# A change to a kernel

A Trainium2 kernel in raw Bass. Each change is traced through the code before it is run; then its result is given, and at the end why.

## The inputs

From the reference program:

~~~python
D_MODEL = 1024
BATCH = 1
SEQ = 256
DEPTH = 1
D_MIX = D_MODEL
SC_WIDTH = D_MIX // 4
SC_GROUPS = 4
SC_KERNEL = 3
GDN_WIDTH = D_MIX // 2
GDN_HEADS = 4
GDN_HEAD_DIM = GDN_WIDTH // GDN_HEADS
GDN_CONV = 4
GDN_CHUNK = 64
SB_WIDTH = D_MIX - SC_WIDTH - GDN_WIDTH
SB_HEADS = 4
SB_HEAD_DIM = SB_WIDTH // SB_HEADS
SB_BLOCK = 128
D_FF = 256 * ((8 * D_MODEL // 3 + 255) // 256)
FFN_CONV = 3
NORM_EPS = 1e-6
SPLIT_SIZES = (SC_WIDTH, SC_WIDTH, SC_WIDTH,
               GDN_WIDTH, GDN_WIDTH, GDN_WIDTH, GDN_WIDTH, GDN_HEADS, GDN_HEADS,
               SB_WIDTH, SB_WIDTH, SB_WIDTH)
D_IN_PROJ = 3 * SC_WIDTH + 4 * GDN_WIDTH + 2 * GDN_HEADS + 3 * SB_WIDTH
HEAD_DIM = 64
N_DIFF_HEADS = D_MODEL // 256
DIFF_WIDTH = N_DIFF_HEADS * 2 * HEAD_DIM
N_NAT_HEADS = D_MODEL // 128
NAT_WIDTH = N_NAT_HEADS * HEAD_DIM
MIX_WIDTH = DIFF_WIDTH + NAT_WIDTH
GRID_W = 64
NAT_KH_MAX = 8
NAT_KW = 16
Q_BLOCK = 128
N_EXPERTS = 32
TOP_K = 4
D_FF_EXPERT = D_MODEL
MOE_BLOCK = 128
def setup_inputs(seed=0):
    out = dict(first_inputs(seed))
    for name, value in second_inputs(seed + 1).items():
        if name != "x":
            out[name + "_2"] = value
    return out
def setup_inputs(seed=0):
    import zlib
    import numpy as np
    out = dict(_drawn_inputs(seed))
    spreads = {}
    factors = {'g_post_mix_2': 2.681,
     'lam_k2_2': 8.0,
     'g_subln_2': 2.942,
     'nat_rpb_2': 5.052,
     'g_post_ffn_2': 8.0,
     'b1_2': 8.0,
     'b2_2': 8.0}
    for name, (base, spread) in spreads.items():
        noise = np.random.default_rng([zlib.crc32(name.encode()), seed]).standard_normal(out[name].shape)
        drawn = base * np.exp(spread * noise) if base else spread * noise
        out[name] = __import__('jax').numpy.asarray(drawn.astype(out[name].dtype))
    for name, factor in factors.items():
        out[name] = (out[name] * factor).astype(out[name].dtype)
    return out
~~~

## The kernel

This version passes the check below. Parts that the changes do not touch are left out, as marked.

~~~python
from contextlib import ExitStack
import numpy as np
import concourse.bass as bass
from concourse import mybir
F32 = mybir.dt.float32
I32 = mybir.dt.int32
BF16 = mybir.dt.bfloat16
F32R = mybir.dt.float32r
ALU = mybir.AluOpType
ACT = mybir.ActivationFunctionType
AX_X = mybir.AxisListType.X
P = 128
D = 1024
L = 256
# ... lines 15 to 21 left out
NE = 32
TOPK = 4
CAP = 32
# ... lines 25 to 38 left out
NPMAX = 64
CO, _at = {}, 0
for _n, _w in (("ident", P), ("ones", P), ("slot", P), ("before", P), ("count", NPMAX),
# ... lines 42 to 54 left out
def first_block_and_moe(nc, consts, vecs, stream, bada, rows, natb, w1, w2, b1, b2, x, out):
    ctx = ExitStack()
    with ctx:
# ... lines 58 to 62 left out
        flat = ctx.enter_context(nc.psum_tensor("acc", [P, 8 * 512], F32))
        sems = {}
        def S(name):
            if name not in sems:
                sems[name] = ctx.enter_context(nc.semaphore(name))
            return sems[name]
# ... lines 69 to 91 left out
        def bank(b, n=1):
# ... lines 93 to 114 left out
        ident, ones, before, after = const("ident"), const("ones"), const("before"), const("after")
# ... lines 116 to 200 left out
        RM, PMT, GTT = temp(NPMAX), temp(256), temp(256)
        MAXPASS = L // CAP
# ... lines 203 to 207 left out
        AT, YS, GS, XG = temp(256), temp(256), temp(256), three(temp(256), 2)
        SG, SGT = three(temp(256), T), temp(256)
        PP, GP = three(temp(T * NPMAX), T), three(temp(T * NPMAX), T)
        OH, OHB = at(A8_AT, NPMAX), at(A8_AT + NPMAX, CAP // 2).bitcast(BF16)
        SEL = three(at(A8_AT + NPMAX + CAP // 2, T * CAP), T)
        passes = ctx.enter_context(nc.sbuf_tensor("passes", [1, 72 + 2 * NE], I32))
        H2R = XN
        LP, STACK, GATE4 = XN[:, 0, 0:256], AT[:, 0:NE], three(GS, T)
# ... lines 216 to 247 left out
        def _(sp):
# ... lines 249 to 309 left out
            def expert_in_turn(i, n):
                return sp.value_load(passes[0:1, bass.ds(72 + ESTEP * i + n // 6, 1)], min_val=0, max_val=NE - 1)
            def last_pass(i, n):
                return sp.value_load(passes[0:1, bass.ds(72 + NE + ESTEP * i + n // 6, 1)], min_val=0, max_val=NPMAX - 1)
# ... lines 314 to 338 left out
        def pe_norm(i):
            pe = nc.tensor
            pe.wait_ge(S("xn"), T * i)
            for k in range(KC):
                for t in range(T):
                    o = 512 * (k // 2) + 256 * (k % 2) + 128 * t
                    last = nc.tensor.transpose(flat[:, o:o + 128], XN[:, t, 128 * k:128 * k + 128], ident)
# ... lines 346 to 373 left out
        def split_columns(i, slot, hi, regions, norm=None, past_up=None):
            first = [len(regions) == 2 or j % 2 == 0 for j in range(len(regions))]
# ... lines 376 to 382 left out
            for j, (o, cols, t) in enumerate(regions):
                for k in range(KC):
                    if norm is not None and j == 0 and k % 2 == 0:
                        nc.tensor.wait_ge(S("x_split"), 4 * (norm - 1) + (X_ORDER if norm == 3 else IN_ORDER)[k // 2] + 1)
                    one(o, cols, t, wh, xh, start=(k == 0 and first[j]), stop=False, skip_group_check=True)
# ... lines 388 to 396 left out
        def in_regions(j):
            made = []
            for g in (2 * j, 2 * j + 1):
                a0 = 256 * (g % 2)
                for c in range(2):
                    o = flat[:, 512 * (g % 4) + 256 * c:512 * (g % 4) + 256 * c + 256]
                    if g in (8, 9, 10):
                        made.append((o, slice(a0, a0 + 256), c))
                    else:
                        made.append((o, slice(a0 + 128 * c, a0 + 128 * c + 128), None))
            return made
# ... lines 408 to 444 left out
        def _(pe):
            mm = nc.tensor.matmul
            def keep_busy(b, n, width):
                for _ in range(n):
                    mm(flat[:, 512 * b:512 * b + width], ident, at(CST, width), start=True, stop=True)
# ... lines 450 to 489 left out
            for m in range(M8):
                t, h = divmod(m, NH)
                last = nc.tensor.transpose(flat[:, 3072 + 128 * m:3072 + 128 * m + 128],
                                           KT[:, L * h + P * t:L * h + P * t + P], ident)
# ... lines 494 to 496 left out
            for m in range(M8):
                for b in range(2):
                    r, c = tile(b, m)
                    last = mm(flat[r, 2048 + GCH * m:2048 + GCH * m + GCH], XIT[r, c], ident[r, r], start=True, stop=True)
# ... lines 501 to 544 left out
            for m in range(M8):
                t, h = divmod(m, NH)
                last = nc.tensor.transpose(flat[:, 3072 + 128 * m:3072 + 128 * m + 128],
                                           VT[:, L * h + P * t:L * h + P * t + P], ident)
# ... lines 549 to 667 left out
            def turn_gated(t):
                pe.wait_ge(S("og"), t + 1)
                for h in range(NH):
                    last = nc.tensor.transpose(flat[:, 1024 + 512 * t + 128 * h:1024 + 512 * t + 128 * h + 128],
                                               OG[:, 512 * t + 128 * h:512 * t + 128 * h + 128], ident)
# ... lines 673 to 682 left out
            def picks(g, b):
                for k in range(4):
                    last = mm(flat[:, 512 * b + 4 * k:512 * b + 4 * k + 4], MODR[g][:, 128 * k:128 * k + 128], ident[:, 0:128:32],
                              start=True, stop=True)
                return last
            def gate_rows(i, b):
                for h in range(2):
                    q = 2 * i + h
                    last = mm(bank(b + h), ident[:, 32 * q:32 * q + 1].broadcast_to([P, P]), MODR[1 + i], start=True, stop=True)
# ... lines 692 to 789 left out
            def in2_regions(j):
                made = []
                for g in (2 * j, 2 * j + 1):
                    b, a0 = 4 + g % 3, 256 * (g % 2)
                    if j in (2, 5):
                        made.append((g, bank(b), slice(0, 512), g % 2, True, True))
                    else:
                        made += [(g, flat[:, 512 * b + 256 * c:512 * b + 256 * c + 256], slice(a0 + 128 * c, a0 + 128 * c + 128),
                                  None, c == 0, c == 1) for c in range(2)]
                return made
# ... lines 800 to 842 left out
            def turn(v):
# ... lines 844 to 846 left out
                for kt in range(T):
                    for qt in range(T):
                        o = 1024 + 512 * (v % 2) + 256 * kt + 128 * qt
                        last = nc.tensor.transpose(flat[:, o:o + 128],
                                                   PA[v % 2][:, 256 * qt + 128 * kt:256 * qt + 128 * kt + 128], ident)
# ... lines 852 to 862 left out
            def diff_turned():
                pe.wait_ge(*step("d_scaled"))
                for v in range(NH):
                    for qt in range(T):
                        o = (3584, 2048)[v // 2] + 256 * (v % 2) + 128 * qt
                        last = nc.tensor.transpose(flat[:, o:o + 128], DO[:, 256 * v + 128 * qt:256 * v + 128 * qt + 128], ident)
# ... lines 869 to 965 left out
            for k in range(4):
                nc.tensor.transpose(flat[:, 128 * k:128 * k + 128], HT[:, k, 0:128], ident)
# ... lines 968 to 972 left out
            for k in range(4, KC):
                last = nc.tensor.transpose(flat[:, 128 * k:128 * k + 128], HT[:, k, 0:128], ident)
# ... lines 975 to 980 left out
            for t in range(T):
                mm(flat[0:32, 3136:3137], MASK[:, t, :], ones[:, 0:1], start=(t == 0), stop=(t == T - 1))
            for t in range(T):
                last = mm(flat[0:32, 3137:3137 + NE], ones[:, 0:32], MASK[:, t, :], start=(t == 0), stop=(t == T - 1))
            last.then_inc(*signal("pos"))
            for k in range(KC):
                last = nc.tensor.transpose(flat[:, 1024 + 128 * k:1024 + 128 * k + 128], HT[:, k, 128:256], ident)
            last.then_inc(S("h2r"), 1)
            pe.wait_ge(*step("cnr"))
            mm(flat[0:32, 2560:2592], POS[0:32].broadcast_to([32, 32]), ident[0:32, 0:32], start=True, stop=True)
            mm(flat[0:32, 2592:2624], CNR[0:32].broadcast_to([32, 32]), ident[0:32, 0:32], start=True, stop=True)\
              .then_inc(*signal("posrow"))
            pe.wait_ge(S("gate"), 2)
            for t in range(T):
                o = 3584 + 128 * t
                nc.tensor.transpose(flat[0:32, o:o + 128], PM[:, t, :], ident)
                last = mm(flat[:, o + 256:o + 384], GATE4[:, t, :], ident, start=True, stop=True)
            last.then_inc(*signal("pmt"))
            pe.wait_ge(*step("perm"))
            mm(flat[0:1, 2624:2656], CCE[0:32], PERM[0:32], start=True, stop=True)
            mm(flat[0:1, 2656:2688], CNR[0:32], PERM[0:32], start=True, stop=True)
            mm(flat[0:1, 2688:2720], const("rank")[0:32, NE + 1:NE + 2], PERM[0:32], start=True, stop=True)
            mm(flat[0:1, 2720:2721], CNR[0:32], ones[0:32, 0:1], start=True, stop=True).then_inc(*signal("cum"))
            pe.wait_ge(*step("pmt_in"))
            pe.wait_ge(S("oh"), 2)
            for t in range(T):
                o = 2048 + NPMAX * t
                mm(flat[:, o:o + NPMAX], PMT[0:32, 128 * t:128 * t + 128], OH[0:32], start=True, stop=False)
                last = mm(flat[:, o:o + NPMAX], ones[0:32, :], RM[0:32], start=False, stop=True)
            last.then_inc(*signal("pp"))
            for t in range(T):
                o = 3584 + NPMAX * t
                last = mm(flat[:, o:o + NPMAX], GTT[0:32, 128 * t:128 * t + 128], OH[0:32], start=True, stop=True)
            last.then_inc(*signal("gp"))
            def gather():
                for t in range(T):
                    for q in range(4):
                        last = mm(flat[32 * q:32 * q + 32, 3072:3328], SEL[:, t, :], H2R[:, t, 256 * q:256 * q + 256],
                                  start=(t == 0), stop=(t == T - 1))
                last.then_inc(S("g"), 1)
            def gather_transpose():
                for b in range(2):
                    last = nc.tensor.transpose(flat[:, 3584 + 128 * b:3584 + 128 * b + 128], GS[:, 128 * b:128 * b + 128], ident)
                last.then_inc(S("h"), 1)
            def scatter(turn, signal):
                for q, t in ((0, turn), (2, turn), (1, 1 - turn), (3, 1 - turn)):
                    r = slice(32 * q, 32 * q + 32)
                    o = 1024 * t + 256 * q
                    last = mm(flat[:, o:o + 256], SGT[r, 128 * t:128 * t + 128], YS[r, :], start=False, stop=False,
                              skip_group_check=True)
                last.then_inc(S(signal), 1)
            def up1(loaded):
                for kk in range(4):
                    wp = loaded(kk)
                    for b in range(2):
                        for q in range(4):
                            last = mm(flat[32 * q:32 * q + 32, 2048:2560], XG[:, b, 32 * kk:32 * kk + 32],
                                      wp[:, 2048 * b + 512 * q:2048 * b + 512 * q + 512],
                                      start=(kk == 0 and b == 0), stop=(kk == 3 and b == 1))
                        if kk == 0 and b == 0:
                            for q in range(4):
                                mm(flat[32 * q:32 * q + 32, 2048:2560], OHB[0:3 * NE, :], B1P[0:3 * NE, 512 * q:512 * q + 512],
                                   start=False, stop=False)
                    if kk < 3:
                        last.then_inc(S("wused"), 1)
                last.then_inc(S("w1"), 1)
            def down1(loaded):
                for c in range(KC):
                    if c % 4 == 0:
                        wp = loaded(4 + c // 4)
                    for q in range(4):
                        last = mm(flat[32 * q:32 * q + 32, 3072:3328],
                                  AT[:, 128 * (c % 2) + 32 * (c // 2):128 * (c % 2) + 32 * (c // 2) + 32],
                                  wp[:, 1024 * (c % 4) + 256 * q:1024 * (c % 4) + 256 * q + 256],
                                  start=(c == 0), stop=(c == KC - 1))
                    if c == 3:
                        last.then_inc(S("w2_half"), 1)
                last.then_inc(S("w2"), 1)
            def up_pass(p, loaded):
                pe.wait_ge(S("xg"), p + 1)
                pe.wait_ge(S("ohb"), p + 1)
# ... lines 1062 to 1086 stand in the diff
            pe.wait_ge(S("g_in"), 1)
            gather_transpose()
            pe.wait_ge(S("b_in"), 64)
            for q in range(4):
                t, h = divmod(q, 2)
                r = slice(32 * q, 32 * q + 32)
                mm(bank(q), GTT[r, 128 * t:128 * t + 128], B2[r, 512 * h:512 * h + 512], start=True, stop=False, skip_group_check=True)\
                  .then_inc(S("b2_in"), 1)
            pe.wait_ge(S("b1_parts"), B1PARTS)
            pe.wait_ge(*step("cum_in"))
            for j in range(NE):
                def loaded(r):
                    n = 6 * j + r
                    s = n % NSLOT
                    pe.wait_ge(S(f"slot{s}_loaded"), 16 * (slot_base[s] + n // NSLOT + 1))
                    return slot_of(n)
                first = pe.value_load(passes[0:1, j:j + 1], min_val=0, max_val=NPMAX - 1)
                turns = pe.value_load(passes[0:1, j + NE:j + NE + 1], min_val=1, max_val=L // CAP)
                with pe.Fori(0, turns) as r:
# ... lines 1106 to 1111 stand in the diff
                n[0] += 1
                ins.then_inc(S(name), 1)
                eng.wait_ge(S(name), n[0])
            return link
        def table_of(func, to=1):
            nc.scalar.activation(warm[:, to:to + 1], warm[:, 0:1], func)
        def act_square(i):
            a = nc.scalar
            for t in range(1 if i == 1 else T):
                if i == 1:
                    a.wait_ge(S("x0_in"), 16)
                else:
                    a.wait_ge(S(f"x{i}"), t + 1)
                a.activation(XN[:, t, :], X[:, t, :], ACT.Square, accum_out=ssq[:, t:t + 1]).then_inc(S("ssq"), 1)
        def act_rstd(i):
            a = nc.scalar
            act_square(i)
            a.wait_ge(S("rinv"), NORMS.index(i) + 1)
            a.activation(rstd, mean, ACT.Sqrt).then_inc(S("rstd"), 1)
            a.wait_ge(S("vec_in"), 16)
        def act_x_hi(i, scale):
            a = nc.scalar
            act_rstd(i)
            for b in range(4):
                a.wait_ge(S("xT"), 4 * (i - 1) + b + 1)
                for k in (2 * b, 2 * b + 1):
                    last = a.activation(XHI[:, k, :], flat[:, 256 * k:256 * k + 256], ACT.Copy, scale=scale[:, k:k + 1])
                last.then_inc(S("x_hi"), 1)
        def act_norm(i, scale, shift):
            a = nc.scalar
            act_rstd(i)
            for b in (1, 3):
                a.wait_ge(S("xT"), 4 * (i - 1) + b + 1)
                for k in (2 * b, 2 * b + 1):
                    last = a.activation(HT[:, k, :], flat[:, 256 * k:256 * k + 256], ACT.Identity,
                                        bias=shift[:, k:k + 1], scale=scale[:, k:k + 1])
                last.then_inc(S("hT_act"), 1)
        def w_hi(eng, i):
            n = SPLIT[i]
            slot = piece(eng, n)
            if i >= 2:
                eng.wait_ge(S("hi_used"), i - 1)
                eng.wait_ge(S("lo_ready"), i - 1)
            if eng is nc.vector:
                eng.tensor_copy(HI[i % 2], slot).then_inc(S("hi_dve"), 1)
            else:
                eng.activation(HI[i % 2], slot, ACT.Copy).then_inc(S("hi_act"), 1)
        def w_lo(i):
            v, s = nc.vector, SPLIT[i] % NSLOT1
            wait_hi(v, i)
            v.tensor_tensor(LO[s], ring[:, s, :], HI[i % 2].bitcast(F32), ALU.subtract).then_inc(S("lo_ready"), 1)
        def rows_hi(n, dst, signal):
            a = nc.scalar
            a.activation(dst, piece(a, n), ACT.Copy).then_inc(S(signal), 1)
        def rows_lo(n, hi, ready, turn, signal):
            v, s = nc.vector, n % NSLOT1
            v.wait_ge(S(ready), turn)
            v.tensor_tensor(LO[s], ring[:, s, :], hi.bitcast(F32), ALU.subtract).then_inc(S(signal), 1)
        def dve_rstd(link, i):
            v = nc.vector
            v.wait_ge(S("ssq"), SQUARES[i])
            link(v.tensor_scalar(mean, ssq[:, 0:2], 1.0 / D, EPS, ALU.mult, ALU.add))
            v.reciprocal(mean, mean).then_inc(S("rinv"), 1)
            v.wait_ge(S("rstd"), NORMS.index(i) + 1)
            for t in range(T):
                v.tensor_scalar(XN[:, t, :], X[:, t, :], rstd[:, t:t + 1], None, ALU.mult).then_inc(S("xn"), 1)
        def dve_x_lo(i, scale):
            v = nc.vector
# ... lines 1180 to 1204 left out
        def _(a):
# ... lines 1206 to 1210 left out
            f(three(HI[0], KC)[:, :, 256:512], three(piece(a, SPLIT[0]), KC)[:, :, 256:512], ACT.Copy).then_inc(S("hi0_act"), 1)
            w_hi(a, 1)
            a.wait_ge(*step("ab"))
            f(AB[0:16], flat[0:16, 2048:2304], ACT.Copy).then_inc(*signal("ab_in"))
# ... lines 1215 to 1221 left out
            def first_tap(j):
                dst = (KT, VT, QT)[j]
                for pp in range(2):
                    g = 2 * j + pp
                    a.wait_ge(S("proj"), g + 1)
                    for c in range(2):
                        ch = 2 * pp + c
                        last = f(dst[:, L * ch:L * ch + L], flat[:, 512 * (g % 4) + 256 * c:512 * (g % 4) + 256 * c + 256],
                                 ACT.Copy, scale=gconv[:, 4 * j + ch, 3:4])
                    last.then_inc(S("gconv_first"), 1)
            def copied(g, dst, func=ACT.Copy, scale=1.0):
# ... lines 1233 to 1251 left out
            for m in range(M8):
                f(KD[:, 128 * m:128 * m + 128], flat[:, 3072 + 128 * m:3072 + 128 * m + 128], ACT.Copy, scale=KDS[:, m:m + 1])
            for m in range(M8):
                last = f(VK[:, 256 * m + 128:256 * m + 256], flat[:, 3072 + 128 * m:3072 + 128 * m + 128], ACT.Copy, scale=EGC[:, m:m + 1])
# ... lines 1256 to 1259 left out
            f(XI, bank(4), ACT.Copy).then_inc(*signal("xi_in"))
# ... lines 1261 to 1263 left out
            def evacuate_y(l):
                a.wait_ge(S("y"), l)
                f(YL, bank(4), ACT.Copy).then_inc(S("yl"), 1)
# ... lines 1267 to 1275 left out
            for m in range(M8):
                last = f(VK[:, 256 * m:256 * m + 128], flat[:, 3072 + 128 * m:3072 + 128 * m + 128], ACT.Copy, scale=KNORM[:, m:m + 1])
# ... lines 1278 to 1290 left out
            f(three(U, M8), flat[:, 2048:4096].rearrange("p (m c) -> p m c", m=M8)[:, :, 0:128], ACT.Copy)
            f(three(NW, M8), flat[:, 2048:4096].rearrange("p (m c) -> p m c", m=M8)[:, :, 128:256], ACT.Copy, scale=-1.0)\
# ... lines 1293 to 1297 left out
            f(S1, bank(4), ACT.Copy).then_inc(*signal("s1"))
# ... lines 1299 to 1301 left out
            f(S2, bank(6), ACT.Copy).then_inc(*signal("s2_in"))
# ... lines 1303 to 1310 left out
            f(S3, bank(6), ACT.Copy).then_inc(*signal("s3_in"))
# ... lines 1312 to 1324 left out
            for t in range(T):
                a.wait_ge(S("y_turned"), t + 1)
                f(MO_YHI[:, 0:4, 128 * t:128 * t + 128], three(bank(2 + t), NH), ACT.Copy, scale=vec("gnorm")).then_inc(S("y_gdn_hi"), 1)
# ... lines 1328 to 1336 left out
            for hp in range(2):
                a.wait_ge(S("sb_o"), hp + 1)
                f(MO_YHI[:, 6 + hp, :], flat[:, 2048 + 512 * hp:2048 + 512 * hp + 256], ACT.Copy).then_inc(S("sb_y"), 1)
# ... lines 1340 to 1344 left out
            for j in range(PUP):
# ... lines 1346 to 1350 left out
                for c in range(4):
                    last = f(uc[:, 256 * c:256 * c + 256], flat[:, o + 256 * c:o + 256 * c + 256], ACT.Copy,
# ... lines 1353 to 1367 left out
            def projected(g):
                a.wait_ge(S("proj2"), g + 1)
                dst = (DQ, DK, DV, NQ, NK, NV)[g // 2][:, 512 * (g % 2):512 * (g % 2) + 512]
                f(dst, bank(4 + g % 3), ACT.Copy, scale=0.125 if g // 2 in (0, 3) else 1.0).then_inc(S("proj2_in"), 1)
# ... lines 1372 to 1378 left out
            def evac(v):
# ... lines 1380 to 1384 left out
                f(PT[v % 2], bank(2 + v % 2), ACT.Copy).then_inc(S("pt"), 1)
            def diff_o(v):
                a.wait_ge(S("ov"), v + 1)
                o = 3584 + 256 * (v % 2)
                f(DO[:, 256 * v:256 * v + 256], flat[:, o:o + 256], ACT.Copy)
# ... lines 1390 to 1393 left out
            def nat_y(p):
# ... lines 1395 to 1398 left out
                f(OUT_YHI[:, 4 + p, :], flat[:, o:o + 256], ACT.Copy)
                f(YN[p % 2], flat[:, o:o + 256], ACT.Copy).then_inc(S("nat_y"), 1)
# ... lines 1401 to 1429 left out
            diff_o(2)
            evac(3)
            diff_o(3)
            projected(8)
            table_of(ACT.Sqrt, 2)
            projected(9)
            a.wait_ge(*step("d_var"))
            f(DRS, DVAR, ACT.Sqrt).then_inc(*signal("d_root"))
            table_of(ACT.Exp)
            a.wait_ge(S("hi_used"), i_in2 + 5)
            a.wait_ge(S("lo_ready"), i_in2 + 5)
            rows_hi(N_OF["out", 0], OUT_HI[0], "out_w_hi0")
            probs(8)
            probs(9)
            a.wait_ge(*used(N_OF["in2", 4]))
            rows_hi(N_OF["out", 1], OUT_HI[1], "out_w_hi1")
            a.wait_ge(*step("yd_turned"))
            a.wait_ge(S("hi_used"), i_in2 + 6)
            f(OUT_YHI[:, 0:2, :], three(bank(7), 2), ACT.Copy, scale=sub8)
            f(OUT_YHI[:, 2:4, :], three(bank(4), 2), ACT.Copy, scale=sub8).then_inc(*signal("yd_hi"))
            probs(10)
            evac(4)
            projected(10)
            probs(11)
            projected(11)
            evac(5)
            probs(12)
            probs(13)
            evac(6)
            evac(7)
            nat_y(0)
            probs(14)
            probs(15)
            evac(8)
            evac(9)
            nat_y(1)
            nat_y(2)
            evac(10)
            evac(11)
            nat_y(3)
            table_of(ACT.Sqrt)
            for i in range(4):
                a.wait_ge(S("out_done"), i + 1)
                f((bank(1), bank(2), bank(3), XN[:, 1, 512:1024])[i], bank(OUT_BANKS[i]), ACT.Square, accum_out=ssq[:, i:i + 1]).then_inc(S("ssq"), 1)
            a.wait_ge(S("rinv"), NORMS.index("m") + 1)
            f(rstd, mean, ACT.Sqrt).then_inc(S("rstd"), 1)
            act_norm(4, GW2, MODC[:, 16:24])
            a.wait_ge(*step("lgp"))
            f(LP, flat[:, 2048:2304], ACT.Copy).then_inc(*signal("lgp_in"))
            table_of(ACT.Exp)
            a.wait_ge(*step("lgs"))
            f(EE, EE, ACT.Exp).then_inc(*signal("ee"))
            a.wait_ge(S("h2r"), 1)
            f(H2R[:, 0, :], bank(0, 2), ACT.Copy).then_inc(S("h2r_in"), 1)
            a.wait_ge(*step("pmt"))
            f(PMT[0:32], flat[0:32, 3584:3840], ACT.Copy)
            f(GTT, flat[:, 3840:4096], ACT.Copy).then_inc(*signal("pmt_in"))
            a.wait_ge(S("h2r"), 2)
            f(H2R[:, 1, :], bank(2, 2), ACT.Copy).then_inc(S("h2r_in"), 1)
            a.wait_ge(S("h"), 1)
            f(XG.rearrange("p a b -> p (a b)"), flat[:, 3584:3840], ACT.Copy).then_inc(S("xg"), 1)
            a.wait_ge(*step("cum_in"))
            n_passes = a.value_load(passes[0:1, 64:65], min_val=NE, max_val=NPMAX - 1)
            with a.Fori(0, NE) as j:
                first = a.value_load(passes[0:1, bass.ds(j, 1)], min_val=0, max_val=NPMAX - 1)
                turns = a.value_load(passes[0:1, bass.ds(j + NE, 1)], min_val=1, max_val=MAXPASS)
                with a.Fori(0, turns) as r:
# ... lines 1497 to 1514 stand in the diff
            f(rstd, mean, ACT.Sqrt).then_inc(S("rstd"), 1)
        @block.vector
        def _(v):
            link = linked(v, "dve_chain")
            tt, ts, stt = v.tensor_tensor, v.tensor_scalar, v.scalar_tensor_tensor
            v.memset(warm, 1.0).then_inc(S("warm"), 1)
            v.memset(HT[:, 0:2, :], 1.0).then_inc(S("warm"), 1)
            v.wait_ge(S("x1_in"), 16)
            stt(XN[:, 1, :], X[:, 1, :], 1.0, X[:, 1, :], ALU.mult, ALU.mult, accum_out=ssq[:, 1:2]).then_inc(S("ssq"), 1)
            dve_rstd(link, 1)
            v.wait_ge(S("vec_in"), 16)
            link(v.tensor_copy(WAB[:, :, 0:8], three(vec("ab"), KC)))
            tt(WAB[:, :, 8:16], three(vec("ab"), KC), WAB[:, :, 0:8].bitcast(F32), ALU.subtract)
            v.wait_ge(S("ident_in"), 16)
            tt(PAIR[0:16], ident[0:16, 0:8], ident[0:16, 8:16], ALU.add).then_inc(*signal("wab"))
            dve_x_lo(1, vec("norm_mix"))
            v.tensor_copy(three(HI[0], KC)[:, :, 0:256], three(piece(v, SPLIT[0]), KC)[:, :, 0:256]).then_inc(S("hi_dve"), 1)
            v.wait_ge(S("hi0_act"), 1)
            w_lo(0)
            v.wait_ge(S("const_in"), 16)
            ab = flat[:, 2560:2576].rearrange("p (t c) -> p t c", t=T)
            v.wait_ge(*step("ab_sum"))
            link(tt(three(u8, T), ab[:, :, 0:4], vec("dtb").unsqueeze(1).broadcast_to([P, T, 4]), ALU.add))
            v.tensor_copy(three(e8, T), ab[:, :, 4:8])
            link(stt(v8, u8, -1.0, u8, ALU.mult, ALU.max))
            ts(u8, u8, 0.0, None, ALU.max).then_inc(*signal("gu"))
            w_lo(1)
            v.wait_ge(*step("e_gates"))
            link(ts(e8, e8, 1.0, None, ALU.add))
            v.reciprocal(BET, e8)
            v.wait_ge(*step("gl"))
            link(tt(u8, u8, v8, ALU.add))
            stt(three(A8, T), three(u8, T), -1.0, ea4.unsqueeze(1).broadcast_to([P, T, 4]), ALU.mult, ALU.mult).then_inc(*signal("a8"))
            v.wait_ge(*step("gcol"))
            v.tensor_copy(GLAST, flat[:, 2056:2064])
            link(v.tensor_copy(GCOL, flat[:, 2048:2056]))
            tt(EGL, GLAST, GCOL, ALU.subtract).then_inc(*signal("egl"))
            m64 = lambda z: z.unsqueeze(2).broadcast_to([P, M8, GCH])
            link(tt(three(GM, M8), later.unsqueeze(1).broadcast_to([P, M8, GCH]), m64(GCOL), ALU.add))
            gconv = three(vec("gconv"), 12)
            def taps(j):
                dst = (KT, VT, QT)[j]
                for pp in range(2):
                    g = 2 * j + pp
                    v.wait_ge(S("gconv_first"), g + 1)
                    for tap in (2, 1, 0):
                        sh = 3 - tap
                        for c in range(2):
                            ch = 2 * pp + c
                            o = 512 * (g % 4) + 256 * c
                            d = dst[:, L * ch + sh:L * ch + L]
                            last = stt(d, flat[:, o:o + 256 - sh], gconv[:, 4 * j + ch, tap:tap + 1], d, ALU.mult, ALU.add)
                        if tap:
                            link(last)
                    last.then_inc(S("gconv_done"), 1)
            taps(0)
            v.wait_ge(*step("decays"))
            gb = flat[:, 3072:4096].rearrange("p (m c) -> p m c", m=M8)
            for b in range(2):
                r = slice(GCH * b, GCH * b + GCH)
                last = tt(three(DT, M8)[r], gb[r, :, GCH * b:GCH * b + GCH], three(GM, M8)[r], ALU.subtract)
            last.then_inc(*signal("dt_arg"))
            w_lo(2)
            v.wait_ge(*step("kk"))
            link(tt(three(YL, M8), three(bank(5), M8), eye.unsqueeze(1).broadcast_to([P, M8, GCH]), ALU.mult))
            link(v.tensor_reduce(SK, three(YL, M8), AX_X, ALU.add))
            link(ts(SK, SK, EPS, None, ALU.add))
# ... lines 1582 to 1625 left out
            for h in range(NH):
                last = stt(A1T[:, 128 * h:128 * h + 128], ident, eg[:, h, 127:128], flat[:, 3072 + 128 * h:3072 + 128 * h + 128], ALU.mult, ALU.add)
# ... lines 1628 to 1632 left out
            for h in range(NH):
                last = stt(A2T[:, 128 * h:128 * h + 128], ident, eg[:, NH + h, 63:64], flat[:, 3584 + 128 * h:3584 + 128 * h + 128], ALU.mult, ALU.add)
# ... lines 1635 to 1898 left out
                    stt(X[:, t, :], XN[:, t, :], rstd[:, t:t + 1], X[:, t, :], ALU.mult, ALU.add).then_inc(S(signal), 1)
            gated("m", OUT_BANKS, G1B, "x4")
            v.wait_ge(S("x4"), T)
            dve_rstd(link, 4)
            dve_hT(4, GW2, MODC[:, 16:24])
            v.tensor_reduce(STACK, ident.rearrange("p (q e) -> p e q", q=4), AX_X, ALU.add).then_inc(*signal("stack"))
            v.memset(IR[:, :, 4:8], -3.0e38)
            link(v.memset(LX[:, :, 32:36], -3.0e38))
            v.wait_ge(*step("lg"))
            link(tt(LG, three(flat[:, 2560:2624], T), vec("brt").unsqueeze(1).broadcast_to([P, T, NE]), ALU.add))
            link(v.tensor_copy(LX[:, :, 0:32], LG))
            for t in range(T):
                link(v.max(V8[:, t, :], LG[:, t, :]))
            link(v.tensor_copy(IR[:, :, 0:4], V8[:, :, 0:4]))
            for t in range(T):
                link(v.match_replace(MR[:, t, 0:36], IR[:, t, :], LX[:, t, 0:36], 3.0e38))
            tt(MASK, MR[:, :, 0:32], LG, ALU.not_equal).then_inc(*signal("mask"))
            tt(EE, LG, V8[:, :, 0:1].broadcast_to([P, T, NE]), ALU.subtract).then_inc(*signal("lgs"))
            v.wait_ge(*step("mask"))
            v.wait_ge(*step("ee"))
            link(tt(EE, EE, MASK, ALU.mult))
            link(v.tensor_reduce(GSUM, EE, AX_X, ALU.add))
            link(v.reciprocal(GSUM, GSUM))
            tt(GATE4.rearrange("p t (q e) -> p t q e", q=4), EE.unsqueeze(2).broadcast_to([P, T, 4, NE]),
               GSUM.unsqueeze(2).unsqueeze(3).broadcast_to([P, T, 4, NE]), ALU.mult).then_inc(S("gate"), 1)
            v.wait_ge(*step("pos"))
            link(stt(PM, MASK, -1000.0, three(flat[:, 3072:3136], T), ALU.mult, ALU.add))
            ts(PM, PM, 1000.0, None, ALU.add).then_inc(S("gate"), 1)
            cnt, count, rank = flat[0:32, 3136:3137], const("count")[0:32, :], const("rank")[0:32, :]
            ts(KEY[0:32], cnt, float(NE), rank[:, NE:NE + 1], ALU.mult, ALU.add)
            link(ts(C32[0:32], cnt, 1.0 / CAP, None, ALU.mult))
            link(stt(KEYS[0:32], flat[0:32, 3137:3137 + NE], float(NE), rank[:, 0:NE], ALU.mult, ALU.add))
            ts(ABOVE[0:32, 1, :], count[:, 0:NE], C32[0:32], None, ALU.is_lt)
            link(ts(ABOVE[0:32, 0, :], KEYS[0:32], KEY[0:32], None, ALU.is_gt))
            link(v.tensor_reduce(RANK[0:32], ABOVE[0:32], AX_X, ALU.add))
            ts(CNR[0:32], RANK[0:32, 1:2], 1.0, None, ALU.max)
            stt(KEYS[0:32], rank[:, NE + 8:], RANK[0:32, 0:1], count[:, 0:NE], ALU.is_equal, ALU.mult,
                accum_out=POS[0:32]).then_inc(*signal("cnr"))
            v.wait_ge(*step("cnr"))
            ts(PERM[0:32], count[:, 0:NE], POS[0:32], None, ALU.is_equal)
            v.wait_ge(*step("posrow"))
            link(ts(KEYS[0:32], flat[0:32, 2560:2592], POS[0:32], None, ALU.is_lt))
            link(tt(KEYS[0:32], KEYS[0:32], flat[0:32, 2592:2624], ALU.mult))
            v.tensor_reduce(CCE[0:32], KEYS[0:32], AX_X, ALU.add).then_inc(*signal("perm"))
            v.wait_ge(*step("perm"))
            link(tt(CCI[0:32], CCE[0:32], CNR[0:32], ALU.add))
            link(ts(OH[0:32], count, CCI[0:32], None, ALU.is_lt))
            stt(OH[0:32], count, CCE[0:32], OH[0:32], ALU.is_ge, ALU.mult).then_inc(S("oh"), 1)
            link(ts(RM[0:32], count, CCE[0:32], -float(CAP), ALU.subtract, ALU.mult))
            v.wait_ge(S("oh"), 1)
            tt(RM[0:32], RM[0:32], OH[0:32], ALU.mult).then_inc(S("oh"), 1)
            slot = const("slot")
            def select(p):
                for t in range(T):
                    last = ts(SEL[:, t, :], slot[:, 0:CAP], PP[:, t, bass.ds(p, 1)], None, ALU.is_equal)
                last.then_inc(S("sel"), 1)
            v.wait_ge(*step("cum"))
            v.tensor_copy(passes[0:1, 0:32], flat[0:1, 2624:2656])
            v.tensor_copy(passes[0:1, 32:64], flat[0:1, 2656:2688])
            link(v.tensor_copy(LAST[0:1], flat[0:1, 2624:2656]))
            stt(passes[0:1, 72 + NE:72 + 2 * NE], LAST[0:1], -1.0, flat[0:1, 2656:2688], ALU.add, ALU.add)
            v.tensor_copy(passes[0:1, 72:72 + NE], flat[0:1, 2688:2720])
            v.tensor_copy(passes[0:1, 64:65], flat[0:1, 2720:2721]).then_inc(*signal("cum_in"))
            v.wait_ge(*step("pp"))
            link(v.tensor_copy(PP, three(flat[:, 2048:2048 + T * NPMAX], T)))
            select(0)
            for part in (1, 2):
# ... lines 1966 to 1972 stand in the diff
            def bias_row(p):
                v.tensor_copy(OHB[0:3 * NE, :], OH[0:3 * NE, bass.ds(p, 1)].broadcast_to([3 * NE, CAP])).then_inc(S("ohb"), 1)
            def select_gated(p):
                for t in range(T):
                    last = ts(SG[:, t, :], slot, PP[:, t, bass.ds(p, 1)], GP[:, t, bass.ds(p, 1)], ALU.is_equal, ALU.mult)
                last.then_inc(S("sg"), 1)
            def swiglu(p):
                v.wait_ge(S("w1"), p + 1)
                ts(GLU, flat[:, 2048:2304], 7.0, None, ALU.min).then_inc(S("glu"), 1)
                ts(LIN, flat[:, 2304:2560], 7.0, -7.0, ALU.min, ALU.max).then_inc(S("lin"), 1)
                v.wait_ge(S("lin"), p + 1)
                v.wait_ge(S("glu"), p + 1)
                stt(LIN, LIN, 1.0, GLU, ALU.add, ALU.mult).then_inc(S("hid"), 1)
                v.wait_ge(S("hid"), p + 1)
                v.wait_ge(S("sig"), p + 1)
                tt(LIN, LIN, SIG, ALU.mult).then_inc(S("act"), 1)
            bias_row(0)
            select_gated(0)
            v.wait_ge(S("g"), 1)
            v.tensor_copy(GS, flat[:, 3072:3328]).then_inc(S("g_in"), 1)
            v.wait_ge(*step("cum_in"))
            with v.Fori(0, NE) as j:
                first = v.value_load(passes[0:1, bass.ds(j, 1)], min_val=0, max_val=NPMAX - 1)
                turns = v.value_load(passes[0:1, bass.ds(j + NE, 1)], min_val=1, max_val=MAXPASS)
                with v.Fori(0, turns) as r:
                    p = pass_of(first, r)
                    v.wait_ge(S("g"), p + 1)
# ... lines 2000 to 2008 stand in the diff
                    v.wait_ge(S("scat_a"), p + 1)
                    v.tensor_copy(AT, ATALL[:, bass.ds(256 * r, 256)]).then_inc(S("at_in"), 1)
                    v.wait_ge(S("sgtp"), p + 1)
                    select_gated(p + 1)
            gated("e", (0, 1, 2, 3), G2B, "x5")
def _constants():
    c = np.zeros((P, NCONST), np.float32)
    i, j = np.arange(P)[:, None], np.arange(P)[None, :]
    def put(name, a):
        o, w = CO[name]
        c[:, o:o + w] = a
    chunk = (i // GCH) == (j // GCH)
    put("ident", i == j)
    put("ones", 1.0)
    put("before", i < j)
    put("after", i > j)
    put("slot", j % CAP)
    put("count", np.broadcast_to(np.arange(NPMAX)[None], (P, NPMAX)))
    put("upto", (i <= j) & chunk)
    put("same", chunk)
    row, col = np.arange(P)[:, None] % GCH, np.arange(GCH)[None, :]
    put("level", np.concatenate([-1.0 * (((row >> (l + 1)) == (col >> (l + 1))) & ((row >> l) % 2 == 0) & ((col >> l) % 2 == 1))
                                 for l in range(6)], 1))
    put("eye", row == col)
    put("later", BIG * (col < row))
    put("dist", np.concatenate([np.abs(np.arange(L)[None] - (P * t + i)) for t in range(T)], 1))
    col = np.arange(P)[:, None] % 64
    start = np.clip(col - 8, 0, 48)
    cc = np.arange(64)[None]
    e = np.arange(NE)
    key = NE - 1 - e + 1.0e6 * (e == 0) + 0.5e6 * (e == 1)
    rank = np.zeros((P, 2 * NE + 8), np.float32)
    rank[:, 0:NE] = key
    rank[0:NE, NE], rank[0:NE, NE + 1] = key, e
    pairs = [(NE - 1 - i, 2 + i) for k in range(5) for i in (k, k + 5, k + 10)]
    rank[:, NE + 8:] = [0, 1] + [r for pair in pairs for r in pair]
    put("rank", rank)
    put("window", np.where((cc >= start) & (cc < start + 16), 0.0, -BIG))
    return c
def _layout(inputs):
    g = {k: np.asarray(v) for k, v in inputs.items()}
    def cols(v):
        return v.reshape(-1, P).T
    vec = np.zeros((P, NVEC), np.float32)
    def put(name, a):
        o, w = VO[name]
        vec[:a.shape[0], o:o + w] = a
    put("norm_mix", cols(g["w_norm_mix"][0]))
    put("norm_ffn", cols(g["w_norm_ffn"][0]))
    put("pre_mix", cols(g["g_pre_mix_2"][0]))
    put("pre_ffn", cols(g["g_pre_ffn_2"][0]))
    put("sconv", g["w_sconv"][0].reshape(3, 2, P).transpose(2, 1, 0).reshape(P, 6))
    gc = g["w_gdn_conv"][0].reshape(4, 3, 4, P)[:, [1, 2, 0]]
    put("gconv", gc.transpose(3, 1, 2, 0).reshape(P, 48))
    put("gnorm", g["w_gdn_norm"][0][:, None])
    put("subln", g["g_subln_2"][0][:, None])
    put("lam", np.stack([g[n][0] for n in ("lam_q1_2", "lam_q2_2", "lam_k1_2", "lam_k2_2")], 1))
    put("c", cols(g["c_2"][0]))
    win = g["w_mix_in"][0]
    put("ab", win[:, 2816:2824].reshape(KC, P, 8).transpose(1, 0, 2).reshape(P, 64))
    put("alog", np.broadcast_to(g["gdn_a_log"], (P, 4)))
    put("dtb", np.broadcast_to(g["gdn_dt_bias"], (P, 4)))
    put("brt", np.broadcast_to(g["b_router_2"], (P, NE)))
    fc = g["w_ffn_conv"][0].reshape(3, 2, PUP, 2, P)
    put("fconv", fc.transpose(4, 2, 1, 3, 0).reshape(P, PUP * 12))
    put("router", g["w_router_2"][0].reshape(KC, P, NE).transpose(1, 0, 2).reshape(P, KC * NE))
    def by_columns(w):
# ... lines 2076 to 2117 left out
~~~

## The check

Each version is built for the chip and then run in the instruction-level simulator with its race detector on. The run must end, and the outputs must be finite and agree with the reference within bounds. A version can fail by a data race, a semaphore race, a deadlock, NaN or inf, wrong values, a read of memory that it has not written, or a refusal by the build. The simulator fills memory that was never written with NaN and refuses most reads of bytes that still belong to an earlier tile.

## Change 1, to the kernel above

~~~diff
--- before.py
+++ after.py
@@ -1062,25 +1062,25 @@
                 up1(loaded)
                 pe.wait_ge(S("sel"), p + 2)
                 gather()
+                pe.wait_ge(S("g_in"), p + 2)
+                gather_transpose()
                 pe.wait_ge(S("act"), p + 1)
                 for b in range(2):
                     last = nc.tensor.transpose(flat[:, 2560 + 128 * b:2560 + 128 * b + 128], LIN[:, 128 * b:128 * b + 128], ident)
                 last.then_inc(S("at"), 1)
-                pe.wait_ge(S("g_in"), p + 2)
-                gather_transpose()
             def down_pass(p, loaded):
+                pe.wait_ge(S("y_in"), p + 1)
+                pe.wait_ge(S("sgt_in"), p + 1)
+                pe.wait_ge(S("b2_in"), 4)
+                scatter(0, "scat_a")
                 pe.wait_ge(S("sg"), p + 1)
                 for t in range(T):
                     last = nc.tensor.transpose(flat[:, 2048 + 128 * t:2048 + 128 * t + 128], SG[:, t, :], ident)
                 last.then_inc(S("sgtp"), 1)
+                pe.wait_ge(S("scat_a"), p + 1)
+                scatter(1, "scat")
                 pe.wait_ge(S("at_in"), p + 1)
                 down1(loaded)
-                pe.wait_ge(S("b2_in"), 4)
-                pe.wait_ge(S("sgt_in"), p + 1)
-                pe.wait_ge(S("y_in"), p + 1)
-                scatter(0, "scat_a")
-                pe.wait_ge(S("scat_a"), p + 2)
-                scatter(1, "scat")
             pe.wait_ge(S("sel"), 1)
             pe.wait_ge(S("h2r_in"), 2)
             gather()
@@ -1106,6 +1106,12 @@
                     up_pass(first + r, loaded)
                 with pe.Fori(0, turns) as r:
                     down_pass(first + r, loaded)
+            n_passes = pe.value_load(passes[0:1, 64:65], min_val=NE, max_val=NPMAX - 1)
+            pe.wait_ge(S("y_in"), n_passes + 1)
+            pe.wait_ge(S("sgt_in"), n_passes + 1)
+            scatter(0, "scat_a")
+            pe.wait_ge(S("scat_a"), n_passes + 1)
+            scatter(1, "scat")
         def linked(eng, name):
             n = [0]
             def link(ins):
@@ -1497,18 +1503,21 @@
                     p = first + r
                     a.wait_ge(S("glu"), p + 1)
                     f(SIG, GLU, ACT.Sigmoid, scale=1.702).then_inc(S("sig"), 1)
+                    a.wait_ge(S("g"), p + 2)
+                    f(GS, flat[:, 3072:3328], ACT.Copy).then_inc(S("g_in"), 1)
+                    a.wait_ge(S("h"), p + 2)
+                    f(XG.rearrange("p a b -> p (a b)"), flat[:, 3584:3840], ACT.Copy).then_inc(S("xg"), 1)
                     a.wait_ge(S("at"), p + 1)
                     f(ATALL[:, bass.ds(256 * r, 256)], flat[:, 2560:2816], ACT.Copy).then_inc(S("at_kept"), 1)
-                    a.wait_ge(S("h"), p + 2)
-                    f(XG.rearrange("p a b -> p (a b)"), flat[:, 3584:3840], ACT.Copy).then_inc(S("xg"), 1)
                 with a.Fori(0, turns) as r:
                     p = first + r
                     a.wait_ge(S("sgtp"), p + 1)
+                    a.wait_ge(S("scat"), p + 1)
                     f(SGT, flat[:, 2048:2304], ACT.Copy).then_inc(S("sgt_in"), 1)
                     a.wait_ge(S("w2"), p + 1)
                     f(YS, flat[:, 3072:3328], ACT.Copy).then_inc(S("y_in"), 1)
             table_of(ACT.Sqrt)
-            a.wait_ge(S("scat"), n_passes)
+            a.wait_ge(S("scat"), n_passes + 1)
             for i in range(4):
                 f(bank(4 + i), bank(i), ACT.Square, accum_out=ssq[:, i:i + 1]).then_inc(S("ssq"), 1)
             a.wait_ge(S("rinv"), NORMS.index("e") + 1)
@@ -1966,7 +1975,8 @@
                 link(v.tensor_copy(OH[NE * part:NE * part + NE, :], OH[0:NE, :]))
             v.wait_ge(*step("gp"))
             link(v.tensor_copy(GP, three(flat[:, 3584:3584 + T * NPMAX], T)))
-            v.memset(AT, 0.0).then_inc(S("scat_a"), 1)
+            v.memset(SGT, 0.0).then_inc(S("sgt_in"), 1)
+            v.memset(YS, 0.0).then_inc(S("y_in"), 1)
             def pass_of(first, r):
                 return nc.s_assert_within(first + r, 0, NPMAX - 2, skip_runtime_bounds_check_because=(
                     "256 tokens with 4 experts each fill at most 63 passes of 32 tokens over 32 experts"))
@@ -2000,9 +2010,6 @@
                     select(p + 1)
                     swiglu(p)
                     bias_row(p + 1)
-                    v.wait_ge(S("g"), p + 2)
-                    v.wait_ge(S("h"), p + 1)
-                    v.tensor_copy(GS, flat[:, 3072:3328]).then_inc(S("g_in"), 1)
                 with v.Fori(0, turns) as r:
                     p = pass_of(first, r)
                     v.wait_ge(S("at_kept"), p + 1)
~~~

### Trace

1. The diff, in order.
   - `up_pass`: the `g_in` wait and `gather_transpose()` (bank 7, flat 3584:3840) move ahead of the `act` wait and the LIN transposes (bank 5, 2560:2816).
   - `down_pass`: the waits on `y_in`, `b2_in`, `sgt_in` and both scatters (banks 0 to 3) move to the front, before and around the SG transposes (bank 4, 2048:2304) and before `down1` (bank 6, 3072:3328). The `scat_a` wait becomes p+1.
   - After the expert loop, PE loads `n_passes` and runs one more pair of scatters.
   - ACT up loop: GS is now copied here from bank 6, then XG from bank 7, then ATALL from bank 5.
   - ACT down loop: a `scat` wait is added before the SGT write. The final `scat` wait becomes `n_passes + 1`.
   - DVE: the AT memset becomes memsets of SGT and YS, with increments of `sgt_in` and `y_in`. The GS copy and its two waits leave the up loop.

2. Semaphore values, first trip p=0. The memsets put `sgt_in` and `y_in` at 1, so `pe.wait_ge(S("y_in"), p + 1)` and the `sgt_in` wait pass. The scatter adds zero rows, and `scat_a` becomes 1. The SG transposes raise `sgtp` to 1, scatter(1) raises `scat` to 1, ACT writes SGT (`sgt_in` 2), `down1` raises `w2` to 1, and ACT writes YS (`y_in` 2). At p=1 the waits ask for 2. With N passes the last trip leaves both at N+1, which the tail asks for, and `scat` ends at N+1, which ACT asks for. Counts agree.

3. Could the DVE and ACT increments of `sgt_in` or `y_in` meet one wait in either order? ACT's first needs `sgtp` 1, which follows PE's waits at 1. The value 1 can come only from DVE. `scat_a` now has PE increments only.

4. Does the up loop deadlock? PE in pass p: `up1`, wait `sel` p+2, `gather()` (`g` p+2), wait `g_in` p+2. DVE does `select(p + 1)` before `swiglu(p)`, so `sel` arrives. ACT waits `glu` p+1, which needs only `w1`, does SIG, then GS on `g` p+2. PE proceeds to `h`, ACT to XG. DVE's `act` needs `sig`, given before GS. PE then makes `at`. No cycle.
   In the down loop, DVE's AT copy waits `at_kept` and `scat_a` p+1, both available before PE's `at_in` wait. No cycle there either.

5. Operands and buffers. ACT reads PSUM into SBUF for GS, which is legal. GS is overwritten at pass p after `g` p+2. Its former reader is the transpose that raised `h` to p+1, which ACT had already awaited for the preceding XG (before the loops for the first). XG is overwritten after `h` p+2, which PE issues after `up1(p)`. AT is overwritten after `scat_a` p+1, issued behind `down1(p-1)` on PE, and the Trainium skill states that matmuls start and complete in program order. All three hold.

6. Bank 5: XG now precedes ATALL on ACT, so `xg` p+2 no longer shows that the ATALL read of pass p is done. Can the next LIN transposes overwrite bank 5 too soon? PE first waits `act` p+2, DVE's `act` waits `sig` p+2, and ACT raises that `sig` after the ATALL copy on its FIFO queue. That closes it, for turns inside an expert and across experts.

7. Scatter row tiles. scatter(0) sends q=0 into bank 0 and q=1 into bank 2, while scatter(1) sends q=1 into bank 0 and q=0 into bank 2. The Trainium skill says different row tiles may not write one bank at once. The `scat_a` p+1 wait separates the halves. scatter(0) of p+1 waits for `y_in` p+2, which hangs on `w2` p+1, issued after scatter(1) of p. Closed.

8. Bank 4 across an expert boundary. ACT's read is `f(SGT, flat[:, 2048:2304], ACT.Copy).then_inc(S("sgt_in"), 1)`. In the former code PE waited `sgt_in` inside the same `down_pass`, before leaving it. Now the wait for that increment stands at the next `down_pass`. With one turn per expert, take expert 0 at p=0 and expert 1 at p=1. PE's order is: SG transposes(0), scatter(1), `down1(0)`, then `up_pass(1)`, whose `up1` writes flat 2048:2560 in bank 4. Is there a wait between ACT's read and that write?
   - `xg` ≥ 2 was raised by ACT in the up loop of pass 0, before the SGT copy.
   - `ohb` ≥ 2 was raised by DVE's `bias_row(1)` in the up loop of pass 0.
   - `at_in` ≥ 1, inside `down_pass(0)`, comes from DVE after `at_kept` and `scat_a`, neither of which follows the SGT copy.
   - `loaded(kk)` waits for weight DMAs. The issuing lines are left out. The printed slot signals of these passes, `wused`, `w1`, `w2_half` and `w2`, are all PE increments.
   None carries `sgt_in` 2. The first PE wait for it is `sgt_in` p+1 = 2 in `down_pass(1)`, after `up1(1)`. The ACT read and the PE write of bank 4 are unordered.

9. Bank 6 across the same boundary. ACT's `f(YS, flat[:, 3072:3328], ACT.Copy)` starts on `w2` 1 and raises `y_in` to 2. PE's `up_pass(1)` calls `gather()`, which writes flat 3072:3328, after `sel` ≥ 3. DVE's `select(2)` waits `g` ≥ 2, reached in pass 0, and DVE's preceding down loop waits `at_kept`, `scat_a` and `sgtp` only. So `gather()` does not wait for the YS read either. PE sees `y_in` 2 only in `down_pass(1)`.

10. Could ACT's queue order close steps 8 and 9 through `sig`, as in step 6? `sig` 2 does follow both copies on ACT, but it reaches PE through `act` 2, and PE waits for that after `up1(1)` and after `gather()`. The order arrives too late. A middle expert repeats this. Inside an expert with two turns, `down_pass(p+1)` waits first and is safe. At the last expert the tail waits `y_in` and `sgt_in`, and no `up1` follows.

11. Same-bank access by PE and ACT is a hazard that the Trainium skill states the chip does not arbitrate: it raises a collision error. Timing may leave ACT's short read well ahead of the 32 matmuls of `up1`, so the values could still be right, but no semaphore makes it so.

12. Weighing: the counts, the deadlock search, bank 5 and the scatter halves close. Between PE and ACT, two accesses per expert boundary stay open: SGT's read of bank 4 against `up1`, and YS's read of bank 6 against `gather()`. Both come from carrying the `sgt_in` and `y_in` waits past the next up loop, and both occur at every such boundary. The bank 4 pair is met first. The remaining doubt is the unprinted weight-loading lines. The forecast is a data race reported by the detector.

Verdict before the run: it fails with a data race (chance of passing: 9 in 100).

### Result

The version failed with a data race.

~~~text
PsumBankConflict: PSUM bank conflict (core 0): PE WRITE(acc) and the earlier Activation READ(acc) both use PSUM bank 4, partitions 0-31, and nothing orders them: the earlier instruction is Activation instruction #327 and engine PE is only synchronized with Activation instructions through #326.
Prior Instruction I-9593 : ACT Activation wait:S[scat]>=R[Activation_tmp_9589] out=[dt.float32@high_part_set+18072:[[20300, 128], [1, 256]]] in=[dt.float32@acc_set+2048:[[4096, 128], [1, 256]], 0, 1, 0] func=ActivationFunctionType.Copy  update:S[sgt_in]++1
Current Instruction I-4296 :  PE Matmult wait:S[slot6_loaded]>=16 out=[dt.float32@acc_set+2048:[[4096, 32], [1, 512]]] in=[dt.float32@low_set+24576:[[32768, 128], [1, 512]], dt.float32@high_part_set+17560:[[20300, 128], [1, 32]]] start_tensor_calc=True stop_tensor_calc=False tile_size=(128, 32) tile_position=(0, 0) 
~~~

## Trying a fix

Step 8 found this fault: PE's write at `acc` column 2048, the first `up1` matmul of the next expert, and Activation #327's SGT read share bank 4, with Activation known only through #326. Both boundary pairs, this one and step 9's bank 6, need waits for `first + 1`.

~~~diff
--- before.py
+++ after.py
@@ -1057,9 +1057,11 @@
                         last.then_inc(S("w2_half"), 1)
                 last.then_inc(S("w2"), 1)
-            def up_pass(p, loaded):
+            def up_pass(p, first, loaded):
                 pe.wait_ge(S("xg"), p + 1)
                 pe.wait_ge(S("ohb"), p + 1)
+                pe.wait_ge(S("sgt_in"), first + 1)
                 up1(loaded)
                 pe.wait_ge(S("sel"), p + 2)
+                pe.wait_ge(S("y_in"), first + 1)
                 gather()
                 pe.wait_ge(S("g_in"), p + 2)
@@ -1104,5 +1106,5 @@
                 turns = pe.value_load(passes[0:1, j + NE:j + NE + 1], min_val=1, max_val=L // CAP)
                 with pe.Fori(0, turns) as r:
-                    up_pass(first + r, loaded)
+                    up_pass(first + r, first, loaded)
                 with pe.Fori(0, turns) as r:
                     down_pass(first + r, loaded)
~~~

Before an expert's up loop, `first` down passes and one memset have raised each semaphore to `first + 1`, so the waits cover the last SGT and YS reads; `p + 1` would deadlock on an expert's second turn. ACT reaches both copies without the next up pass, so no cycle appears. The scatters stay deferred. The main remaining risk is a second conflict hidden by the first, or aliasing of SGT or YS in unprinted lines; the printed accesses look ordered. Chance of passing: 87 in 100.

The patched version passed the check.

The run confirms that the two waits order both boundary pairs for the detector; the patched version was not run on a chip. It cures the fault and keeps the deferred scatters and, at a boundary, `up1` ahead of the YS wait. It gives up `gather()` running beside the YS copy. The `sgt_in` wait could also stand before the up `Fori`, since its value does not change there. The `y_in` wait was not tested alone.

## Why change 1 failed

A wait placed at the start of the next `down_pass` protects only what follows it there; the next expert's `up_pass` writes the same two banks first. Before the change, PE awaited `sgt_in` and `y_in` inside the same `down_pass`, so no later write could precede ACT's reads. By the rule in step 11, an overlap of the two accesses would harm a run on a chip too.

The trace in hindsight. Step 8 decided it, with the late wait that leaves the pair unordered. Step 9's YS pair is not in the message; the patched version orders it too, by its own wait before `gather()`. Step 8's doubt about the left-out issuing lines is settled: the detector found no order, with the slot wait in place. Step 6's closing of bank 5 and step 7's of the scatter halves hold, and the patched version still relies on both. Step 11 counts only the matmuls on the weights: `up1` issues 36, 32 on the weights and 4 on the bias rows, which does not touch its argument.

To carry over. When a software-pipelining change moves a wait for a PSUM evacuation into the next trip, list every access that another engine makes to the same bank and 32-partition quadrant between the old place of the wait and the new one, other loops included. For each, find an increment that follows the read and that reaches the accessing engine, directly or through other waits, before the access. In step 10, `sig` 2 follows both reads but reaches PE too late.
